# Pool queue: moving the second layer's router loads and the mLSTM gate-weight loads into the attention head loop

A Trainium2 kernel in raw Bass, reviewed for correctness before it was run.

## The reference

~~~python
import jax
import jax.numpy as jnp
from jax import lax
import numpy as np
D_MODEL = 1024
BATCH = 1
SEQ = 256
DEPTH = 2
GRID_W = 64
RMS_EPS = 1e-6
NA_HEADS = 8
NA_HEAD_DIM = 64
NA_WIDTH = NA_HEADS * NA_HEAD_DIM
NA_KR = 8
NA_KC = 16
NA_QC = 16
NA_KCB = 2 * NA_QC
NA_NCB = GRID_W // NA_QC
FN_GROUPS = 8
FN_GROUP_DIM = 64
FN_WIDTH = FN_GROUPS * FN_GROUP_DIM
EVEN_IN = 3 * NA_WIDTH + FN_WIDTH
EVEN_MIX = NA_WIDTH + FN_WIDTH
ML_HEADS = 8
ML_QK_DIM = 64
ML_V_DIM = 128
ML_QK_WIDTH = ML_HEADS * ML_QK_DIM
ML_WIDTH = ML_HEADS * ML_V_DIM
ML_CHUNK = 64
ODD_IN = 2 * ML_QK_WIDTH + 2 * ML_WIDTH + 4 * ML_HEADS
MOE_GROUPS = 4
MOE_EXPERTS_PER_GROUP = 8
MOE_EXPERTS = MOE_GROUPS * MOE_EXPERTS_PER_GROUP
MOE_TOP_K = 2
MOE_FF = 512
MOE_BLOCK = 256
N_EVEN = (DEPTH + 1) // 2
N_ODD = DEPTH // 2
kernel_name = 'hybrid_natten_fnet_mlstm_hmoe_encoder'
def rms_norm(x, gain):
    xf = x.astype(jnp.float32)
    y = xf * lax.rsqrt(jnp.mean(xf * xf, axis=-1, keepdims=True) + RMS_EPS)
    return (y * gain.astype(jnp.float32)).astype(x.dtype)
def neighbourhood_attention(q, k, v, rel_bias):
    B, S, H, dh = q.shape
    rows = S // GRID_W
    kr = min(NA_KR, rows)
    r = jnp.arange(rows)
    row_idx = jnp.clip(r - kr // 2, 0, rows - kr)[:, None] + jnp.arange(kr)[None, :]
    qcol = jnp.arange(GRID_W).reshape(NA_NCB, NA_QC)
    blk_start = jnp.clip(qcol[:, 0] - NA_KC // 2, 0, GRID_W - NA_KCB)
    col_idx = blk_start[:, None] + jnp.arange(NA_KCB)[None, :]
    win_start = jnp.clip(qcol - NA_KC // 2, 0, GRID_W - NA_KC)
    kcol = col_idx[:, None, :]
    col_valid = (kcol >= win_start[..., None]) & (kcol < win_start[..., None] + NA_KC)
    dr = row_idx - r[:, None] + (NA_KR - 1)
    dc = jnp.clip(kcol - qcol[..., None] + (NA_KC - 1), 0, 2 * NA_KC - 2)
    bias = rel_bias.astype(jnp.float32)[:, dr[:, None, None, :, None], dc[None, :, :, None, :]]
    def gather_block(t):
        tg = t.reshape(B, rows, GRID_W, H, dh)
        return jnp.take(jnp.take(tg, row_idx, axis=1), col_idx, axis=3)
    kg = gather_block(k)
    vg = gather_block(v)
    qg = q.reshape(B, rows, NA_NCB, NA_QC, H, dh)
    s = jnp.einsum('brjqhd,brajchd->bhrjqac', qg, kg).astype(jnp.float32) * (dh ** -0.5) + bias[None]
    s = jnp.where(col_valid[:, :, None, :], s, -jnp.inf)
    p = jax.nn.softmax(s.reshape(*s.shape[:-2], kr * NA_KCB), axis=-1).reshape(s.shape)
    o = jnp.einsum('bhrjqac,brajchd->brjqhd', p.astype(v.dtype), vg)
    return o.reshape(B, S, H * dh)
def fourier_mix(u):
    B, S, _ = u.shape
    uf = u.astype(jnp.float32).reshape(B, S, FN_GROUPS, FN_GROUP_DIM)
    z = jnp.fft.fft2(uf, axes=(1, 3), norm='ortho').real
    return z.reshape(B, S, FN_WIDTH).astype(u.dtype)
def even_mixer(xn, w_in, q_gain, k_gain, rel_bias, w_out):
    B, S, _ = xn.shape
    u = xn @ w_in
    q, k, v, ub = jnp.split(u, [NA_WIDTH, 2 * NA_WIDTH, 3 * NA_WIDTH], axis=-1)
    heads = lambda t: t.reshape(B, S, NA_HEADS, NA_HEAD_DIM)
    q = rms_norm(heads(q), q_gain)
    k = rms_norm(heads(k), k_gain)
    a = neighbourhood_attention(q, k, heads(v), rel_bias)
    b = fourier_mix(ub)
    return jnp.concatenate([a, b], axis=-1) @ w_out
def mlstm_chunkwise(q, k, v, log_i, log_f):
    B, H, S, dk = q.shape
    dv = v.shape[-1]
    L = ML_CHUNK
    nc = S // L
    q = q.reshape(B, H, nc, L, dk)
    k = k.reshape(B, H, nc, L, dk)
    v = v.reshape(B, H, nc, L, dv)
    log_i = log_i.reshape(B, H, nc, L)
    b = jnp.cumsum(log_f.reshape(B, H, nc, L), axis=-1)
    g = b[..., -1]
    w_log = g[..., None] - b + log_i
    m_loc = jnp.max(w_log, axis=-1)
    w = jnp.exp(w_log - m_loc[..., None])
    dC = jnp.einsum('bhcl,bhcld,bhcle->bhcde', w, k, v)
    dn = jnp.einsum('bhcl,bhcld->bhcd', w, k)
    def step(carry, xs):
        C, n, m = carry
        g_c, dC_c, dn_c, ml_c = xs
        m_new = jnp.maximum(g_c + m, ml_c)
        a = jnp.exp(g_c + m - m_new)
        c = jnp.exp(ml_c - m_new)
        C_new = a[..., None, None] * C + c[..., None, None] * dC_c
        n_new = a[..., None] * n + c[..., None] * dn_c
        return (C_new, n_new, m_new), (C, n, m)
    init = (jnp.zeros((B, H, dk, dv), jnp.float32), jnp.zeros((B, H, dk), jnp.float32),
            jnp.zeros((B, H), jnp.float32))
    xs = (jnp.moveaxis(g, 2, 0), jnp.moveaxis(dC, 2, 0), jnp.moveaxis(dn, 2, 0), jnp.moveaxis(m_loc, 2, 0))
    _, (C_prev, n_prev, m_prev) = lax.scan(step, init, xs)
    C_prev = jnp.moveaxis(C_prev, 0, 2)
    n_prev = jnp.moveaxis(n_prev, 0, 2)
    m_prev = jnp.moveaxis(m_prev, 0, 2)
    tril = jnp.tril(jnp.ones((L, L), dtype=bool))
    d_log = jnp.where(tril, b[..., :, None] - b[..., None, :] + log_i[..., None, :], -jnp.inf)
    inter_log = b + m_prev[..., None]
    m_out = jnp.maximum(inter_log, jnp.max(d_log, axis=-1))
    d_w = jnp.exp(d_log - m_out[..., None])
    inter_w = jnp.exp(inter_log - m_out)
    s = jnp.einsum('bhcld,bhcsd->bhcls', q, k) * d_w
    num = jnp.einsum('bhcls,bhcse->bhcle', s, v) + inter_w[..., None] * jnp.einsum('bhcld,bhcde->bhcle', q, C_prev)
    den = jnp.sum(s, axis=-1) + inter_w * jnp.einsum('bhcld,bhcd->bhcl', q, n_prev)
    h = num / jnp.maximum(jnp.abs(den), jnp.exp(-m_out))[..., None]
    return h.reshape(B, H, S, dv)
def odd_mixer(xn, w_in, gate_bias, h_gain, w_out):
    B, S, _ = xn.shape
    u = xn @ w_in
    q, k, v, o, gates = jnp.split(
        u, [ML_QK_WIDTH, 2 * ML_QK_WIDTH, 2 * ML_QK_WIDTH + ML_WIDTH, 2 * ML_QK_WIDTH + 2 * ML_WIDTH], axis=-1)
    to_heads = lambda t, d: t.reshape(B, S, ML_HEADS, d).transpose(0, 2, 1, 3).astype(jnp.float32)
    q = to_heads(q, ML_QK_DIM)
    k = to_heads(k, ML_QK_DIM) * (ML_QK_DIM ** -0.5)
    v = to_heads(v, ML_V_DIM)
    gates = (gates.astype(jnp.float32) + gate_bias.astype(jnp.float32)).reshape(B, S, 4, ML_HEADS)
    gates = gates.transpose(2, 0, 3, 1)
    i_fw, f_fw, i_bw, f_bw = gates[0], gates[1], gates[2], gates[3]
    h_fw = mlstm_chunkwise(q, k, v, i_fw, jax.nn.log_sigmoid(f_fw))
    rev = lambda t: jnp.flip(t, axis=2)
    h_bw = rev(mlstm_chunkwise(rev(q), rev(k), rev(v), rev(i_bw), jax.nn.log_sigmoid(rev(f_bw))))
    h = (h_fw + h_bw).transpose(0, 2, 1, 3)
    h = rms_norm(h, h_gain.reshape(ML_HEADS, ML_V_DIM)).reshape(B, S, ML_WIDTH)
    h = h * jax.nn.sigmoid(o.astype(jnp.float32))
    return h.astype(xn.dtype) @ w_out
def hier_route(x2, w_rg, b_rg, w_re, b_re):
    T = x2.shape[0]
    pg = jax.nn.softmax((x2 @ w_rg).astype(jnp.float32) + b_rg.astype(jnp.float32), axis=-1)
    p_top, g_sel = lax.top_k(pg, 1)
    le = ((x2 @ w_re).astype(jnp.float32) + b_re.astype(jnp.float32)).reshape(T, MOE_GROUPS, MOE_EXPERTS_PER_GROUP)
    le_sel = le[jnp.arange(T), g_sel[:, 0]]
    pe = jax.nn.softmax(le_sel, axis=-1)
    v2, i2 = lax.top_k(pe, MOE_TOP_K)
    gate = p_top * v2 / jnp.sum(v2, axis=-1, keepdims=True)
    eid = g_sel * MOE_EXPERTS_PER_GROUP + i2
    return eid.astype(jnp.int32), gate
def expert_mix(x2, eid, gate, w_gate, w_up, w_down):
    T, D = x2.shape
    A = T * MOE_TOP_K
    n_blocks = (A + MOE_EXPERTS * (MOE_BLOCK - 1) + MOE_BLOCK - 1) // MOE_BLOCK
    P = n_blocks * MOE_BLOCK
    flat_e = eid.reshape(-1)
    flat_tok = jnp.broadcast_to(jnp.arange(T, dtype=jnp.int32)[:, None], (T, MOE_TOP_K)).reshape(-1)
    flat_g = gate.reshape(-1)
    order = jnp.argsort(flat_e)
    se, stok, sg = flat_e[order], flat_tok[order], flat_g[order]
    counts = jax.ops.segment_sum(jnp.ones((A,), jnp.int32), flat_e, num_segments=MOE_EXPERTS)
    starts = jnp.cumsum(counts) - counts
    padded = (counts + MOE_BLOCK - 1) // MOE_BLOCK * MOE_BLOCK
    pend = jnp.cumsum(padded)
    pstarts = pend - padded
    dest = pstarts[se] + (jnp.arange(A, dtype=jnp.int32) - starts[se])
    row_tok = jnp.full((P,), T, jnp.int32).at[dest].set(stok)
    row_gate = jnp.zeros((P,), jnp.float32).at[dest].set(sg)
    block_start = jnp.arange(n_blocks, dtype=jnp.int32) * MOE_BLOCK
    block_e = jnp.minimum(jnp.searchsorted(pend, block_start, side='right'), MOE_EXPERTS - 1)
    x_pad = jnp.concatenate([x2, jnp.zeros((1, D), x2.dtype)], axis=0)
    def block_fn(args):
        rows, e = args
        xb = x_pad[rows]
        h = jax.nn.silu(xb @ w_gate[e]) * (xb @ w_up[e])
        return h @ w_down[e]
    y_rows = lax.map(block_fn, (row_tok.reshape(n_blocks, MOE_BLOCK), block_e))
    y = jnp.zeros((T + 1, D), jnp.float32).at[row_tok].add(
        y_rows.reshape(P, D).astype(jnp.float32) * row_gate[:, None])
    return y[:T].astype(x2.dtype)
def hier_moe(xn, w_rg, b_rg, w_re, b_re, w_gate, w_up, w_down):
    B, S, D = xn.shape
    x2 = xn.reshape(B * S, D)
    eid, gate = hier_route(x2, w_rg, b_rg, w_re, b_re)
    return expert_mix(x2, eid, gate, w_gate, w_up, w_down).reshape(B, S, D)
def setup_inputs(seed: int = 0) -> dict:
    key = jax.random.key(seed)
    ks = jax.random.split(key, 21)
    nrm = lambda k, shape, scale: scale * jax.random.normal(k, shape, jnp.float32)
    gate_base = jnp.asarray([0.0, 3.0, 0.0, 3.0], jnp.float32)[None, :, None]
    od_gate_bias = (gate_base + nrm(ks[9], (N_ODD, 4, ML_HEADS), 0.1)).reshape(N_ODD, 4 * ML_HEADS)
    return {
        'x': nrm(ks[0], (BATCH, SEQ, D_MODEL), 1.0),
        'ev_norm': 1.0 + nrm(ks[1], (N_EVEN, D_MODEL), 0.05),
        'ev_w_in': nrm(ks[2], (N_EVEN, D_MODEL, EVEN_IN), D_MODEL ** -0.5),
        'ev_q_gain': 1.0 + nrm(ks[3], (N_EVEN, NA_HEAD_DIM), 0.05),
        'ev_k_gain': 1.0 + nrm(ks[4], (N_EVEN, NA_HEAD_DIM), 0.05),
        'ev_rel_bias': nrm(ks[5], (N_EVEN, NA_HEADS, 2 * NA_KR - 1, 2 * NA_KC - 1), 0.1),
        'ev_w_out': nrm(ks[6], (N_EVEN, EVEN_MIX, D_MODEL), EVEN_MIX ** -0.5),
        'od_norm': 1.0 + nrm(ks[7], (N_ODD, D_MODEL), 0.05),
        'od_w_in': nrm(ks[8], (N_ODD, D_MODEL, ODD_IN), D_MODEL ** -0.5),
        'od_gate_bias': od_gate_bias,
        'od_h_gain': 1.0 + nrm(ks[10], (N_ODD, ML_WIDTH), 0.05),
        'od_w_out': nrm(ks[11], (N_ODD, ML_WIDTH, D_MODEL), ML_WIDTH ** -0.5),
        'moe_norm': 1.0 + nrm(ks[12], (DEPTH, D_MODEL), 0.05),
        'moe_w_rg': nrm(ks[13], (DEPTH, D_MODEL, MOE_GROUPS), D_MODEL ** -0.5),
        'moe_b_rg': nrm(ks[14], (DEPTH, MOE_GROUPS), 0.01),
        'moe_w_re': nrm(ks[15], (DEPTH, D_MODEL, MOE_EXPERTS), D_MODEL ** -0.5),
        'moe_b_re': nrm(ks[16], (DEPTH, MOE_EXPERTS), 0.01),
        'moe_w_gate': nrm(ks[17], (DEPTH, MOE_EXPERTS, D_MODEL, MOE_FF), D_MODEL ** -0.5),
        'moe_w_up': nrm(ks[18], (DEPTH, MOE_EXPERTS, D_MODEL, MOE_FF), D_MODEL ** -0.5),
        'moe_w_down': nrm(ks[19], (DEPTH, MOE_EXPERTS, MOE_FF, D_MODEL), MOE_FF ** -0.5),
    }
def reference(x, ev_norm, ev_w_in, ev_q_gain, ev_k_gain, ev_rel_bias, ev_w_out,
              od_norm, od_w_in, od_gate_bias, od_h_gain, od_w_out,
              moe_norm, moe_w_rg, moe_b_rg, moe_w_re, moe_b_re, moe_w_gate, moe_w_up, moe_w_down):
    for layer in range(DEPTH):
        i = layer // 2
        if layer % 2 == 0:
            x = x + even_mixer(rms_norm(x, ev_norm[i]), ev_w_in[i], ev_q_gain[i], ev_k_gain[i],
                               ev_rel_bias[i], ev_w_out[i])
        else:
            x = x + odd_mixer(rms_norm(x, od_norm[i]), od_w_in[i], od_gate_bias[i], od_h_gain[i], od_w_out[i])
        x = x + hier_moe(rms_norm(x, moe_norm[layer]), moe_w_rg[layer], moe_b_rg[layer], moe_w_re[layer],
                         moe_b_re[layer], moe_w_gate[layer], moe_w_up[layer], moe_w_down[layer])
    return x
_drawn_inputs = setup_inputs
def setup_inputs(seed=0):
    import zlib
    import numpy as np
    out = dict(_drawn_inputs(seed))
    spreads = {}
    factors = {}
    for name, (base, spread) in spreads.items():
        noise = np.random.default_rng([zlib.crc32(name.encode()), seed]).standard_normal(out[name].shape)
        drawn = base * np.exp(spread * noise) if base else spread * noise
        out[name] = jnp.asarray(drawn.astype(out[name].dtype))
    for name, factor in factors.items():
        out[name] = (out[name] * factor).astype(out[name].dtype)
    return out
~~~

## The kernel before

This version passed the check below.

Parts that the change does not touch are left out, as marked.

~~~python
from contextlib import ExitStack
import numpy as np
import concourse.bass as bass
from concourse import mybir
P = 128
F32 = mybir.dt.float32
I32 = mybir.dt.int32
ALU = mybir.AluOpType
ACT = mybir.ActivationFunctionType
AX = mybir.AxisListType.X
ENG = mybir.EngineType
D = 1024
T = 256
TT = T // P
DC = D // P
EPS = 1e-6
GRID_W = 64
HEADS = 8
HP = HEADS // 2
NA_DH = 64
NA_WIN = 16
REL_R, REL_C = 15, 31
REL_SIZE = REL_R * REL_C
BIAS_ROWS = 6
ML_DV = 128
VE = ML_DV + 1
GROUPS, PER_GROUP, FF = 4, 8, 512
EXPERTS = GROUPS * PER_GROUP
ROUTE = GROUPS + EXPERTS
CR = P // 2
QUAD = 4
QUADS = EXPERTS // QUAD
CAP = P // QUAD
MAX_ROUNDS = T // CAP
DN_ROWS = FF // P
COLS = D // QUAD
SLOTS = 11
SLOT = 4096
PIECES = 3 * EXPERTS
LOOP_AT = EXPERTS // 2
STATIC = EXPERTS - 1
APART = (0, STATIC - 1)
NEG = -1e30
G_EV, G_HEADS = 0, DC
G_ROWS = 2 * DC
C_IDENT = 0
C_TRI = C_IDENT + P
C_ONES = C_TRI + P
C_SLOTID = C_ONES + P
C_RANKW = C_SLOTID + T + CAP
C_THR = C_RANKW + EXPERTS
C_COMMON = C_THR + MAX_ROUNDS
HALF = T // 2 + 1
C0_SEQ = 0
EVEN, ODD = HALF // 2 + 1, HALF // 2
# ... lines 56 to 61 left out
QK_SCALE = (1.0, 64 ** -0.5)
# ... lines 63 to 98 left out
AREA = 4128
PLACE = (0, 1, 2, 3, 4, 5, 8, 9, 6, 10, 7)
def build(nc, a, out):
    ctx = ExitStack()
    with ctx:
        def sb(name, width, dt=F32):
            return ctx.enter_context(nc.sbuf_tensor(name, [P, width], dt))
        def sem(name):
            return ctx.enter_context(nc.semaphore(name))
# ... lines 108 to 114 left out
        b_route = sb("b_route", 2 * ROUTE)
        w_gates = sb("w_gates", DC * 32)
        b_gates = sb("b_gates", 32)
        small = sb("small", 96)
        extra_i = sb("items_i", 8, I32)
        psum = ctx.enter_context(nc.psum_tensor("psum", [P, 8, 512], F32))
# ... lines 121 to 155 left out
        ORDER_C = (0, 1, 4, 5, 2, 3)
        BANK_C = (4, 2, 4, 6, 4, 6)
        DENSE = {"A": (0, 1, 2, 3, 8, 9), "C": (8, 9, 10, 0, 1, 2, 7, 8)}
        RING = {"B": tuple(range(SLOTS)), "D": (4, 1, 0, 2, 3, 9, 6, 10, 5, 7, 8)}
# ... lines 160 to 175 left out
        def dense_source(ph, j):
            w_in, w_out, order = ((a["ev_w_in"], a["ev_w_out"], range(4)) if ph == "A"
                                  else (a["od_w_in"], a["od_w_out"], ORDER_C))
            w, b = (w_in, order[j]) if j < len(order) else (w_out, j - len(order))
            rows = "(p c) n -> p c n" if ph == "C" and j < len(order) else "(c p) n -> p c n"
            return w[0, :, b * 512:(b + 1) * 512].rearrange(rows, p=P)
        s_load = {n: sem(f"loaded_{n}") for n in
                  ("x", "x_low", "ident", "cst", "lc0", "lc1", "bias", "qkgain", "gains", "gmoe", "route", "gates")}
        s_first = [sem(f"landed_A_first_part_{k}") for k in range(3)]
        s_hd = sem("two_rows_of_last_down_landed")
# ... lines 186 to 276 left out
        TS = {"T3": slot(6)[:, 0:half_k], "T2": slot(6)[:, half_k:2 * half_k]}
        A = {**carve(area, [("bias", BIAS_ROWS * HEADS * GRID_W), ("st", 160), ("PT2", TT * T)]),
# ... lines 279 to 282 left out
        C = {**carve(area, [("gtok", TT * 32), ("gw", 3 * TT * 16), ("gT", 4 * T), ("F", 2 * T), ("a", 2 * T),
# ... lines 284 to 293 left out
        M = {**carve(area[:, 0:DC * T], [("xT", DC * P), ("GT", TT * P), ("y", COLS), ("sg", P), ("h", P),
# ... lines 295 to 298 left out
        SQ = {0: A["sq"], 1: area[:, DC * T:DC * T + TT * D], 2: C["og"], 3: area[:, DC * T:DC * T + TT * D]}
# ... lines 300 to 310 left out
            if h == 7:
                return A["qk"][:, 0:TT * T]
            return A[f"PT{h % 4}"]
        TS["T4"] = A["AB"]
        lo, hi = (slice(k * half_k, (k + 1) * half_k) for k in range(2))
        w_u, w_v = dense_slot("A", 3), dense_slot("A", 2)
        TS["T1"] = w_v[:, lo]
        XS = [A["mixT"][:, k * DC // 2 * P:(k + 1) * DC // 2 * P].rearrange("p (c n) -> p c n", c=DC // 2) for k in range(4)]
        r1_low = A["PT1"]
        AB = A["AB"].rearrange("p (c n) -> p c n", c=4)
        seqdft = A["lcst"][:, C0_SEQ:C0_CH]
        u_sum, u_diff = A["PT1"], A["PT0"]
        chdft = A["lcst"][:, C0_CH:C0_MASK].rearrange("p (j n) -> p j n", j=3)
        namask = A["lcst"][:, C0_MASK:C0_SIZE]
        ve = C["ve"].rearrange("p (t h e) -> p t h e", t=TT, h=HEADS)
        og = C["og"].rearrange("p (t n) -> p t n", t=TT)
        qkT_c = C["qkT"].rearrange("p (c t) -> p c t", c=8)
        w_g0, w_g1, w_v0, w_v1 = (dense_slot("C", j) for j in range(2, 6))
        TC3 = C["free"]
        XC = [C["h"][:, k * 512:(k + 1) * 512].rearrange("p (c n) -> p c n", c=DC // 2) for k in (1, 0, 2, 3)]
        xc_lo = [xnT_of(2)[:, 0:DC // 2, t * P:(t + 1) * P] for t in range(TT)]
        xc_hi = [xnT_of(2)[:, DC // 2:DC, t * P:(t + 1) * P] for t in range(TT)]
        W_c = [C[f"W{h}"] for h in range(HEADS)]
        h_c = C["h"].rearrange("p (t n) -> p t n", t=TT)
        fw_c = C["fw"].rearrange("p (b t n) -> p b t n", b=2, t=TT)
        g4_c = C["g4"].rearrange("p (t j r n) -> p t j r n", t=TT, j=4, r=4)
        gtok = C["gtok"].rearrange("p (t n) -> p t n", t=TT)
        gw = C["gw"].rearrange("p (j t d h) -> p j t d h", j=3, t=TT, d=2)
        gT = C["gT"].rearrange("p (j t) -> p j t", j=4)
        F_c = C["F"].rearrange("p (d t) -> p d t", d=2)
        a_c = C["a"].rearrange("p (d t) -> p d t", d=2)
        nM = C["nM"].rearrange("p (d t) -> p d t", d=2)
        E_c = C["E"].rearrange("p (d t) -> p d t", d=2)
        aT = C["aT"].rearrange("p (k d t h) -> p k d t h", k=2, d=2, t=TT)
        mixT_c = C["mixT"].rearrange("p (c t) -> p c t", c=DC)
        def h_stats(o, h):
            return C["st"][:, o:o + 2 * HEADS].rearrange("p (t h) -> p t h", t=TT)[:, :, h]
        mlmask = C["lcst"][:, C1_MASK:C1_SEL]
        sel_c = C["lcst"][:, C1_SEL:C1_SIZE].rearrange("p (h n) -> p h n", h=HEADS)
        L3 = M["L"].rearrange("p (t n) -> p t n", t=TT)
        Ss_m = M["Ss"].rearrange("p (t e s) -> p t e s", t=TT, e=QUAD)
        Gs_m = M["Gs"].rearrange("p (t g s) -> p t g s", t=TT, g=QUAD)
        xT_m = M["xT"].rearrange("p (c s) -> p c s", c=DC)
        hT_m = M["hT"].rearrange("p (k s) -> p k s", k=DN_ROWS)
        h_m = M["h"].rearrange("p (n k) -> p k n", k=DN_ROWS)
        rk3 = M["rank"].rearrange("p (t e) -> p t e", t=TT)
        G3 = M["G"].rearrange("p (t e) -> p t e", t=TT)
        def acc(g):
            return bank(g).rearrange("p (t n) -> p t n", t=TT), x3[:, :, g * COLS:(g + 1) * COLS]
        def x_by_rows(g):
            q = COLS // DC
            return x3.rearrange("p t (c q) -> p t q c", c=DC)[:, :, g * q:(g + 1) * q, :]
        def acc_and_x(l, g):
            if l == 1:
                return acc(g)
            return bank(g).rearrange("p (t q c) -> p t q c", t=TT, c=DC), x_by_rows(g)
        block = ctx.enter_context(nc.Block())
        @block.sync
        def _(sp):
            sp.dma_start(ident, a["c_common"][:, C_IDENT:C_TRI]).then_inc(s_load["ident"], 16)
            sp.dma_start(x_in[:, 0], a["x"][0, 0:P, :]).then_inc(s_load["x"], 16)
            for j in range(n_a):
                dst = dense_slot("A", j).rearrange("p (c n) -> p c n", c=DC)
                if j == 0:
                    src = dense_source("A", j)
                    for k in range(3):
                        sp.dma_start(dst[:, 2 * k:2 * k + 2], src[:, 2 * k:2 * k + 2]).then_inc(s_first[k], 16)
                    sp.dma_start(x_in[:, 1], a["x"][0, P:2 * P, :]).then_inc(s_load["x_low"], 16)
                    sp.dma_start(dst[:, 6:DC], src[:, 6:DC]).then_inc(arrived["A", 0][0], 16)
                    continue
                sp.dma_start(dst, dense_source("A", j)).then_inc(arrived["A", j][0], 16)
                if j == 3:
                    sp.dma_start(cst[:, C_TRI:C_COMMON], a["c_common"][:, C_TRI:C_COMMON]).then_inc(s_load["cst"], 16)
            def load(l, kind, e, to):
                name, rows = (("moe_w_gate", DC), ("moe_w_up", DC), ("moe_w_down", DN_ROWS))[kind]
                return sp.dma_start(to.rearrange("p (e f) -> p e f", e=1),
                                    a[name][l, bass.ds(e, 1)].rearrange("e (p r) f -> p e (r f)", r=rows))
            def expert_piece(ph, l, n):
                p, kind = divmod(n, 3)
                if n == SLOTS:
                    rows = a["moe_w_down"][l, p].rearrange("(p r) f -> p r f", r=DN_ROWS)
                    to = piece_slot(ph, n).rearrange("p (r f) -> p r f", r=DN_ROWS)
                    sp.wait_ge(s_gh[ph], 1)
                    sp.dma_start(to[:, DN_ROWS // 2:], rows[:, DN_ROWS // 2:]).then_inc(arrived[ph, n][0], 16)
                    sp.wait_ge(used[ph], 1)
                    sp.dma_start(to[:, 0:DN_ROWS // 2], rows[:, 0:DN_ROWS // 2]).then_inc(arrived[ph, n][0], 16)
                    return
                if n == PIECES - 1:
                    rows = a["moe_w_down"][l, p - 1].rearrange("(p r) f -> p r f", r=DN_ROWS)
                    to = piece_slot(ph, n).rearrange("p (r f) -> p r f", r=DN_ROWS)
                    sp.dma_start(to[:, 0:2], rows[:, 0:2]).then_inc(s_hd, 16)
                    sp.dma_start(to[:, 2:3], rows[:, 2:3]).then_inc(s_h3, 16)
                    sp.dma_start(to[:, 3:4], rows[:, 3:4]).then_inc(arrived[ph, n][0], 16)
                    return
                load(l, kind, p if p < LOOP_AT else p - 1, piece_slot(ph, n)).then_inc(arrived[ph, n][0], 16)
            def last_and_more(ph, l):
                s = ms[l]
                n0 = 3 * LOOP_AT
                sp.wait_ge(used[ph], n0 + 3 - SLOTS)
                sp.wait_ge(s["rounds"], l + 1)
                extra = sp.value_load(extra_i[0:1, l:l + 1], min_val=0, max_val=EXPERTS * (MAX_ROUNDS - 1))
                with sp.Fori(0, extra + 1) as i:
                    e = sp.snap((i + STATIC) % EXPERTS)
                    sp.wait_ge(s["more_slots"], i + 1)
                    sp.sem_inc(s_free, 1)
                    for kind in range(3):
                        load(l, kind, e, piece_slot(ph, n0 + kind)).then_inc(s["more_landed"], 16)
            for n in range(PIECES):
                if n // 3 == LOOP_AT:
                    if n % 3 == 0:
                        last_and_more("B", 0)
                    continue
                if n < 2:
                    sp.wait_ge(used["A"], n + 1)
                elif n < 4:
                    sp.wait_ge(s_pp, 7)
                elif n == 4:
                    sp.wait_ge(s_qms, 1)
                elif n == 5:
                    sp.wait_ge(s_sc, HP)
                    sp.wait_ge(s_f2, 2)
                elif n == 6:
                    sp.wait_ge(s_ssq, 2)
                    sp.wait_ge(s_xTp, 4)
                    sp.wait_ge(s_xd, 2)
                elif n == 7:
                    sp.wait_ge(s_o, HP)
                elif n < 10:
                    sp.wait_ge(s_proj["A"], 2 if n == 8 else 4)
                elif n == 10:
                    sp.wait_ge(s_proj["A"], 4)
                elif n > SLOTS:
                    sp.wait_ge(used["B"], n - SLOTS + 1)
                expert_piece("B", 0, n)
            for j in range(n_c):
                if j < 6:
                    sp.wait_ge(used["B"], PIECES - SLOTS + 1 + j)
                elif j == 6:
                    sp.wait_ge(used["B"], PIECES)
                else:
                    sp.wait_ge(used["C"], 1)
                sp.dma_start(dense_slot("C", j).rearrange("p (c n) -> p c n", c=DC),
                             dense_source("C", j)).then_inc(arrived["C", j][0], 16)
            for n in range(PIECES):
                if n // 3 == LOOP_AT:
                    if n % 3 == 0:
                        last_and_more("D", 1)
                    continue
                if n == 0:
                    sp.wait_ge(s_dl, HEADS)
                    sp.wait_ge(s_pp, 16)
                elif n == 1:
                    sp.wait_ge(s_pp, 17)
                elif n < 4:
                    sp.wait_ge(s_pp, 19 if n == 2 else 21)
                elif n == 4:
                    sp.wait_ge(s_st, HEADS // 2)
                elif n == 5:
                    sp.wait_ge(s_nu, HEADS // 2)
                elif n == 6:
                    sp.wait_ge(s_nu, HEADS)
                    sp.wait_ge(s_hb, 2 * HEADS)
                elif n == 7:
                    sp.wait_ge(s_nu, HEADS)
                elif n == 8:
                    sp.wait_ge(s_hn, 2 * HEADS)
                    sp.wait_ge(s_hTp, HEADS)
                elif n < 11:
                    sp.wait_ge(s_proj["C"], 2 if n == 9 else 4)
                elif n > SLOTS:
                    sp.wait_ge(used["D"], n - SLOTS + 1)
                expert_piece("D", 1, n)
            for g in (0, 2):
                sp.wait_ge(ms[1]["final_v"], 2 * TT + g // 2 + 1)
                sp.dma_start(out[0].rearrange("(t p) d -> p t d", p=P)[:, :, g * COLS:(g + 1) * COLS],
                             acc(g)[1]).then_inc(s_out, 16)
            sp.wait_ge(s_out, 64)
        @block.gpsimd
        def _(pool):
            def bcast(row, n):
                return row.rearrange("(o n) -> o n", o=1).broadcast_to([P, n])
            pool.wait_ge(s_load["x"], 16)
            pool.wait_ge(s_load["x_low"], 16)
            for t in range(TT):
                pool.tensor_copy(x3[:, t].rearrange("p (c q) -> p c q", c=DC),
                                 x_in[:, t].rearrange("p (q c) -> p c q", c=DC)).then_inc(s_xd, 1)
            pool.wait_ge(*arrived["A", 3])
            for r in range(2):
                for k in range(BIAS_ROWS):
                    base = (k + 5 - r) * REL_C + (REL_C // 2 - (GRID_W - 1))
                    src = bass.AP(tensor=a["ev_rel_bias"].tensor, offset=base,
                                  ap=[[1, GRID_W], [REL_SIZE, HEADS], [1, GRID_W]])
                    pool.dma_start(bias_a[GRID_W * r:GRID_W * (r + 1), k], src).then_inc(s_load["bias"], 16)
            pool.wait_ge(s_load["bias"], 16 * 2 * BIAS_ROWS)
            pool.wait_ge(s_load["lc0"], 16)
            every = A["bias"].rearrange("p (n k) -> p n k", k=GRID_W)
            pool.tensor_tensor(every, every, namask.unsqueeze(1).broadcast_to([P, BIAS_ROWS * HEADS, GRID_W]),
                               ALU.add).then_inc(s_biasm, 1)
            route = w_route[:, 0:2 * DC * ROUTE].rearrange("p (l c n) -> p l c n", l=2, c=DC)
            pool.memset(w_route[:, 2 * DC * ROUTE:], 0.0).then_inc(s_rw, 1)
            for l in range(2):
                pool.dma_start(route[:, l, :, 0:GROUPS],
                               a["moe_w_rg"][l].rearrange("(p c) n -> p c n", p=P)).then_inc(s_load["route"], 16)
                pool.dma_start(route[:, l, :, GROUPS:ROUTE],
                               a["moe_w_re"][l].rearrange("(p c) n -> p c n", p=P)).then_inc(s_load["route"], 16)
                pool.dma_start(b_route[:, l * ROUTE:l * ROUTE + GROUPS],
                               bcast(a["moe_b_rg"][l], GROUPS)).then_inc(s_load["route"], 16)
                pool.dma_start(b_route[:, l * ROUTE + GROUPS:(l + 1) * ROUTE],
                               bcast(a["moe_b_re"][l], EXPERTS)).then_inc(s_load["route"], 16)
            pool.dma_start(w_gates[:, :].rearrange("p (c n) -> p c n", c=DC),
                           a["od_w_in"][0, :, 3072:3104].rearrange("(p c) n -> p c n", p=P)).then_inc(s_load["gates"], 16)
            pool.dma_start(b_gates[:, :], bcast(a["od_gate_bias"][0], 32)).then_inc(s_load["gates"], 16)
            pool.wait_ge(s_ua["A"], 3)
            pool.wait_ge(s_uv["A"], 4)
            pool.tensor_tensor(u_sum, u_block(0, 3), u_block(1, 3), ALU.add).then_inc(s_ud, 1)
            pool.tensor_tensor(u_diff, u_block(0, 3), u_block(1, 3), ALU.subtract).then_inc(s_ud, 1)
            for h in range(HEADS):
                pool.wait_ge(s_rl, h + 1)
                for t in range(TT):
                    pool.tensor_scalar(P_a[:, h % 4, t], P_a[:, h % 4, t],
                                       A["st"][:, 64 + 2 * h + t:65 + 2 * h + t], None, ALU.mult).then_inc(s_pn, 1)
            pool.wait_ge(s_load["route"], 128)
            pool.wait_ge(s_load["gmoe"], 32)
            each = w_route[:, 0:2 * DC * ROUTE].rearrange("p (k n) -> p k n", n=ROUTE)
            pool.tensor_tensor(each, each, g_dealt[:, 0:2 * DC].unsqueeze(2).broadcast_to([P, 2 * DC, ROUTE]),
                               ALU.mult).then_inc(s_rw, 1)
            pool.wait_ge(used["B"], PIECES)
            pool.dma_start(C["lcst"], a["c_layer1"]).then_inc(s_load["lc1"], 16)
            pool.wait_ge(s_pp, 10)
            pool.wait_ge(s_ts, 7)
            pool.tensor_tensor(w_g1[:, lo], w_g1[:, hi], w_g1[:, lo], ALU.subtract).then_inc(s_cg, 1)
            pool.wait_ge(*arrived["C", 5])
            pool.wait_ge(s_pp, 11)
            pool.tensor_tensor(TC3, w_v1[:, hi], w_v1[:, lo], ALU.subtract).then_inc(s_cg, 1)
            pool.wait_ge(*arrived["C", 4])
            pool.wait_ge(s_cg, 2)
            pool.tensor_tensor(w_v1[:, lo], TC3, w_v0[:, lo], ALU.add).then_inc(s_cg, 1)
            pool.wait_ge(s_pp, 15)
            pool.wait_ge(s_ts, 8)
            pool.tensor_tensor(w_v1[:, lo], w_v1[:, hi], w_v1[:, lo], ALU.subtract).then_inc(s_cg, 1)
        @block.scalar
        def _(act):
            act.dma_start(g_rows[G_EV:G_EV + DC, :], a["ev_norm"].rearrange("l (c p) -> (l c) p", p=P)).then_inc(s_load["gains"], 16)
            act.dma_start(g_rows[G_HEADS:G_HEADS + DC, :], a["od_h_gain"].rearrange("l (c p) -> (l c) p", p=P)).then_inc(s_load["gains"], 16)
            act.dma_start(g_dealt[:, 0:2 * DC].rearrange("p (l c) -> p l c", l=2),
                          a["moe_norm"].rearrange("l (p c) -> p l c", c=DC)).then_inc(s_load["gmoe"], 16)
            act.dma_start(g_dealt[:, 2 * DC:3 * DC].rearrange("p (l c) -> p l c", l=1),
                          a["od_norm"].rearrange("l (p c) -> p l c", c=DC)).then_inc(s_load["gmoe"], 16)
            def norm(n):
                sq = SQ[n]
                for t in range(TT):
                    if n == 0:
                        act.wait_ge(s_load["x_low" if t else "x"], 16)
                    else:
                        act.wait_ge(s_x, TT * n - 1 + t)
                    nc.scalar.activation(sq[:, t * D:(t + 1) * D], (x3 if n else x_in)[:, t], ACT.Square,
                                         accum_out=small[:, 8 + t:9 + t]).then_inc(s_ssq, 1)
                if n % 2:
                    act.wait_ge(s_load["gmoe"], 32)
                    for p in (2, 3):
                        act.wait_ge(s_xTp, 4 * n + p + 1)
                        nc.scalar.copy(xnT_of(n)[:, 2 * p:2 * p + 2, :],
                                       bank(p).rearrange("p (c t) -> p c t", c=2)).then_inc(s_xTa, 1)
                act.wait_ge(s_ms, n + 1)
                nc.scalar.activation(small[:, 12:14], small[:, 10:12], ACT.Sqrt).then_inc(s_rt, 1)
                if n % 2:
                    nc.scalar.activation(small[:, 81:82], ones[:, 0:1], ACT.Exp)
                act.wait_ge(s_rs, n + 1)
            def inv_rms(t):
                return small[:, 14 + t:15 + t]
            def inv_square(t):
                return small[:, 16 + t:17 + t]
            def moe(ph, l):
                s = ms[l]
                norm(2 * l + 1)
                act.wait_ge(s["gsub"], l + 1)
                nc.scalar.activation(M["st"][:, 0:8], M["st"][:, 0:8], ACT.Exp).then_inc(s["gexp"], 1)
                act.wait_ge(s["esub"], l + 1)
                nc.scalar.activation(M["st"][:, 20:22], M["st"][:, 20:22], ACT.Exp).then_inc(s["eexp"], 1)
                def copy_chunks(q):
                    act.wait_ge(s["disp"], 2 * (QUADS * l + q) + 2)
                    for c in range(DC // 2):
                        nc.scalar.activation(xT_m[:, c], bank(6)[:, c * P:(c + 1) * P], ACT.Copy,
                                             scale=g_moe[l][:, c:c + 1]).then_inc(s["xT_a"], 1)
                def last_and_more():
                    act.wait_ge(s["rounds"], l + 1)
                    extra = act.value_load(extra_i[0:1, l:l + 1], min_val=0, max_val=EXPERTS * (MAX_ROUNDS - 1))
                    with act.Fori(0, extra + 1) as i:
                        act.wait_ge(s["more_pe"], i * 4 + 1)
                        for c in range(DC):
                            nc.scalar.activation(xT_m[:, c, 0:CAP], bank(6)[:, c * CAP:(c + 1) * CAP], ACT.Copy,
                                                 scale=g_moe[l][:, c:c + 1]).then_inc(s["more_act"], 1)
                        act.wait_ge(s["more_pe"], i * 4 + 3)
                        nc.scalar.activation(M["sg"], bank(4)[:, 0:P], ACT.Silu).then_inc(s["more_act"], 1)
                        nc.scalar.copy(M["GT"], bank(6)[:, 0:T]).then_inc(s["more_act"], 1)
                        act.wait_ge(s["more_pe"], i * 4 + 4)
                        nc.scalar.copy(M["y"], bank(5)[:, 0:COLS]).then_inc(s["more_act"], 1)
                for e in range(STATIC):
                    if e == LOOP_AT:
                        last_and_more()
                    if e in (0, LOOP_AT):
                        copy_chunks(e // QUAD)
                    act.wait_ge(used[ph], 3 * place(e) + (1 if e == STATIC - 1 else 2))
                    nc.scalar.activation(M["sg"], bank(4)[:, 0:P], ACT.Silu).then_inc(s["silu"], 1)
                    act.wait_ge(s["gtp"], STATIC * l + e + 1)
                    nc.scalar.copy(M["GT"], bank(6)[:, 0:T]).then_inc(s["gtc"], 1)
                    if e % QUAD == QUAD - 1 and e + 1 != LOOP_AT:
                        copy_chunks((e + 1) // QUAD)
                    act.wait_ge(used[ph], 3 * place(e) + 3)
                    nc.scalar.copy(M["y"], bank(5)[:, 0:COLS]).then_inc(s["y"], 1)
                act.wait_ge(s["done"], l + 1)
                for part in range(TT if l == 0 else 1):
                    for g in (1, 3):
                        total_g, x_g = acc_and_x(l, g)
                        if l == 0:
                            total_g, x_g = total_g[:, part], x_g[:, part]
                        nc.scalar.copy(x_g, total_g).then_inc(s["final_a"], 1)
            norm(0)
            for k, name in enumerate(("ev_q_gain", "ev_k_gain")):
                for half in range(2):
                    act.dma_start(small[64 * half:64 * half + 64, k:k + 1],
                                  a[name].rearrange("o d -> d o")).then_inc(s_load["qkgain"], 16)
            for b in range(2):
                act.wait_ge(used["A"], b + 1)
                nc.scalar.activation(u_block(0, b), mbank(2 * b), ACT.Copy,
                                     scale=inv_rms(0)).then_inc(s_ua["A"], 1)
                if b == 0:
                    act.dma_start(A["lcst"], a["c_layer0"]).then_inc(s_load["lc0"], 16)
                if b == 1:
                    act.wait_ge(s_ua["A"], 2)
                    act.wait_ge(s_uv["A"], 2)
                    nc.scalar.activation(A["sq"].rearrange("p (t n) -> p t n", t=TT), qk_a,
                                         ACT.Square).then_inc(s_qsq, 1)
                    act.wait_ge(s_qms, 1)
                    nc.scalar.activation(A["st"][:, 0:32], A["st"][:, 0:32], ACT.Sqrt).then_inc(s_qrt, 1)
            act.wait_ge(s_pp, 1)
            nc.scalar.activation(u_block(0, 2), bank(0), ACT.Copy, scale=inv_rms(0)).then_inc(s_r1, 1)
            nc.scalar.activation(r1_low, bank(0), ACT.Copy, scale=inv_rms(1)).then_inc(s_r1, 1)
            act.wait_ge(s_pp, 4)
            nc.scalar.activation(u_block(0, 3), bank(0), ACT.Copy, scale=inv_rms(0)).then_inc(s_ua["A"], 1)
            def exp_scores(h):
                act.wait_ge(s_mx, h + 1)
                for t in range(TT):
                    nc.scalar.activation(P_a[:, h % 4, t], P_a[:, h % 4, t], ACT.Exp,
                                         bias=A["st"][:, 80 + 2 * h + t:81 + 2 * h + t],
                                         accum_out=A["st"][:, 100 + 2 * h + t:101 + 2 * h + t]).then_inc(s_ex, 1)
            def copy_f1(c):
                act.wait_ge(s_f1, c + 1)
                nc.scalar.copy(AB[:, c, 0:2 * HALF], mbank(6 + c % 2)[:, 0:2 * HALF]).then_inc(s_f1c, 1)
            def copy_probsT(h):
                act.wait_ge(s_pT, h + 1)
                if h >= 4:
                    act.wait_ge(s_pv, h // 2 - 1)
                nc.scalar.copy(PT_a(h).rearrange("p (g j) -> p g j", j=GRID_W)[:, :, ::-1],
                               mbank(4 + h % 2).rearrange("p (g j) -> p g j", j=GRID_W)).then_inc(s_pTc, 1)
            copy_f1(0)
            copy_f1(1)
            copy_f1(2)
            exp_scores(0)
            copy_f1(3)
            exp_scores(1)
            exp_scores(2)
            copy_probsT(0)
            exp_scores(3)
            copy_probsT(1)
            exp_scores(4)
            copy_probsT(2)
            exp_scores(5)
            copy_probsT(3)
            exp_scores(6)
            copy_probsT(4)
            exp_scores(7)
            copy_probsT(5)
            copy_probsT(6)
            copy_probsT(7)
            act.wait_ge(s_load["cst"], 16)
            nc.scalar.activation(small[:, 80:81], ones[:, 0:1], ACT.Sqrt)
            moe("B", 0)
            norm(2)
            def copy_u(j):
                act.wait_ge(used["C"], j + 1)
                b = ORDER_C[j]
                src = mbank(BANK_C[j])
                nc.scalar.activation(qkT_c[:, 4 * b:4 * b + 2, :], src.rearrange("p (c t) -> p c t", c=2), ACT.Copy,
                                     scale=QK_SCALE[b]).then_inc(s_ua["C"], 1)
            copy_u(0)
            act.wait_ge(s_gab, 1)
            nc.scalar.activation(gw[:, 1], gw[:, 0], ACT.Exp, scale=-1.0).then_inc(s_gex, 1)
            act.wait_ge(s_gp1, 1)
            nc.scalar.activation(gw[:, 1], gw[:, 1], ACT.Ln).then_inc(s_gln, 1)
            copy_u(1)
            def decay_exp(h):
                act.wait_ge(s_dl, h + 1)
                nc.scalar.activation(W_c[h], W_c[h], ACT.Exp).then_inc(s_w, 1)
            act.wait_ge(s_pp, 8)
            nc.scalar.activation(og[:, 0, 512:1024], bank(0), ACT.Copy, scale=inv_rms(0)).then_inc(s_r1, 1)
            nc.scalar.activation(og[:, 1, 0:512], bank(0), ACT.Copy, scale=inv_rms(1)).then_inc(s_r1, 1)
            act.wait_ge(s_em, 1)
            nc.scalar.activation(E_c, F_c, ACT.Exp).then_inc(s_eme, 1)
            for h in range(4):
                decay_exp(h)
            act.wait_ge(s_pp, 13)
            act.wait_ge(s_r2, 1)
            p1 = bank(0).rearrange("p (h e) -> p h e", h=4)
            nc.scalar.activation(ve[:, 0, 4:8, 0:ML_DV], p1, ACT.Copy, scale=inv_square(0)).then_inc(s_r1, 1)
            nc.scalar.activation(ve[:, 1, 0:4, 0:ML_DV], p1, ACT.Copy, scale=inv_square(1)).then_inc(s_r1, 1)
            for h in range(4, HEADS):
                decay_exp(h)
            def sigmoid(k, n):
                act.wait_ge(s_cd, n)
                part = og[:, :, k * 512:(k + 1) * 512]
                nc.scalar.activation(part, part, ACT.Sigmoid).then_inc(s_og, 1)
            sigmoid(0, 5)
            def forward(h):
                act.wait_ge(s_rd, h + 1)
                if h >= 2:
                    act.wait_ge(s_hb, 2 * (h - 1))
                for t in range(TT):
                    nc.scalar.activation(fw_c[:, h % 2, t], bank(0)[:, t * VE:t * VE + ML_DV], ACT.Copy,
# ... lines 730 to 766 left out
        def _(dve):
            V = nc.vector
# ... lines 769 to 1125 left out
            dve.wait_ge(s_gt, 1)
            dve.wait_ge(s_load["gates"], 32)
            for t in range(TT):
                V.scalar_tensor_tensor(gtok[:, t], mbank(6)[:, t * 32:(t + 1) * 32], inv_rms(t), b_gates[:, :],
                                       ALU.mult, ALU.add).then_inc(dvc, 1)
            join(2)
# ... lines 1132 to 1190 left out
            SEG = ((0, 0, 0, 0, T), (T, 1, 1, 0, T), (2 * T, 1, 0, 0, P), (2 * T + P, 0, 1, P, P))
# ... lines 1192 to 1277 left out
        def _(pe):
# ... lines 1279 to 1328 left out
            def moe(ph, l):
# ... lines 1330 to 1373 left out
                ORDER_R = (*range(DC // 2, DC), *range(DC // 2))
# ... lines 1375 to 1636 left out
            x_T(2)
            pe.wait_ge(s_load["gates"], 32)
            wg = w_gates[:, :].rearrange("p (c n) -> p c n", c=DC)
            def qk_block(j, b0, chunk0=None, midway=None):
                pe.wait_ge(*arrived["C", j])
# ... lines 1642 to 1796 left out
_INS = ['x', 'ev_norm', 'ev_w_in', 'ev_q_gain', 'ev_k_gain', 'ev_rel_bias', 'ev_w_out',
        'od_norm', 'od_w_in', 'od_gate_bias', 'od_h_gain', 'od_w_out',
        'moe_norm', 'moe_w_rg', 'moe_b_rg', 'moe_w_re', 'moe_b_re', 'moe_w_gate', 'moe_w_up', 'moe_w_down']
def kernel(**inputs):
# ... lines 1801 to 1808 left out
    for name, arr in given.items():
        arrays[f"in_{name}"] = arr
        args[name] = nc.dram_tensor(f"in_{name}", arr.shape, _mybir.dt.from_np(arr.dtype), kind="ExternalInput").ap()
    out = nc.dram_tensor("out_0", (1, T, D), _mybir.dt.float32, kind="ExternalOutput").ap()
# ... lines 1813 to 1816 left out
~~~

## The change

The Pool queue loaded the router weights of both layers and the gate weights of the odd layer before starting its Fourier and attention work. The change issues only layer 0's router loads at that point, through a helper `route_loads(l)`. Layer 1's router tables and the `w_gates`/`b_gates` tables are needed much later, so their loads go into the per-head normalisation loop, where they overlap with the attention phase and leave the early DMA bandwidth to the dense weights.

~~~diff
--- before.py
+++ after.py
@@ -507,26 +507,29 @@
             pool.tensor_tensor(every, every, namask.unsqueeze(1).broadcast_to([P, BIAS_ROWS * HEADS, GRID_W]),
                                ALU.add).then_inc(s_biasm, 1)
             route = w_route[:, 0:2 * DC * ROUTE].rearrange("p (l c n) -> p l c n", l=2, c=DC)
             pool.memset(w_route[:, 2 * DC * ROUTE:], 0.0).then_inc(s_rw, 1)
-            for l in range(2):
+            def route_loads(l):
                 pool.dma_start(route[:, l, :, 0:GROUPS],
                                a["moe_w_rg"][l].rearrange("(p c) n -> p c n", p=P)).then_inc(s_load["route"], 16)
                 pool.dma_start(route[:, l, :, GROUPS:ROUTE],
                                a["moe_w_re"][l].rearrange("(p c) n -> p c n", p=P)).then_inc(s_load["route"], 16)
                 pool.dma_start(b_route[:, l * ROUTE:l * ROUTE + GROUPS],
                                bcast(a["moe_b_rg"][l], GROUPS)).then_inc(s_load["route"], 16)
                 pool.dma_start(b_route[:, l * ROUTE + GROUPS:(l + 1) * ROUTE],
                                bcast(a["moe_b_re"][l], EXPERTS)).then_inc(s_load["route"], 16)
-            pool.dma_start(w_gates[:, :].rearrange("p (c n) -> p c n", c=DC),
-                           a["od_w_in"][0, :, 3072:3104].rearrange("(p c) n -> p c n", p=P)).then_inc(s_load["gates"], 16)
-            pool.dma_start(b_gates[:, :], bcast(a["od_gate_bias"][0], 32)).then_inc(s_load["gates"], 16)
+            route_loads(0)
             pool.wait_ge(s_ua["A"], 3)
             pool.wait_ge(s_uv["A"], 4)
             pool.tensor_tensor(u_sum, u_block(0, 3), u_block(1, 3), ALU.add).then_inc(s_ud, 1)
             pool.tensor_tensor(u_diff, u_block(0, 3), u_block(1, 3), ALU.subtract).then_inc(s_ud, 1)
             for h in range(HEADS):
                 pool.wait_ge(s_rl, h + 1)
+                if h == 4:
+                    route_loads(1)
+                pool.dma_start(w_gates[:, :].rearrange("p (c n) -> p c n", c=DC),
+                               a["od_w_in"][0, :, 3072:3104].rearrange("(p c) n -> p c n", p=P)).then_inc(s_load["gates"], 16)
+                pool.dma_start(b_gates[:, :], bcast(a["od_gate_bias"][0], 32)).then_inc(s_load["gates"], 16)
                 for t in range(TT):
                     pool.tensor_scalar(P_a[:, h % 4, t], P_a[:, h % 4, t],
                                        A["st"][:, 64 + 2 * h + t:65 + 2 * h + t], None, ALU.mult).then_inc(s_pn, 1)
             pool.wait_ge(s_load["route"], 128)
~~~

## The check

The check is the build for the chip, then a run in the instruction-level simulator with its race detector on. The run must end, and the outputs must be finite and agree with the reference within bounds. The ways it can end:

A. it passes
B. a data race: two accesses to the same memory (SBUF, PSUM or DRAM) that nothing orders, a PSUM bank conflict among them
C. a semaphore race: a wait that different increments can meet, or an increment or clear that is not ordered with a wait and can change what the wait sees
D. deadlock or hang: instructions wait on each other for ever, whether the build finds the cycle, the simulator stops, or the run times out
E. NaN or inf turns up in an output or on the way
F. wrong values: finite, but they differ from the reference by more than the check allows
G. a read of memory that was never written or still holds another tile's data, or an access out of bounds
H. the build refuses the kernel: no space, an operand or instruction that the hardware rules do not allow, or a check of the builder such as low-precision accumulation
I. the chip stops the program with an error

## The review, before the run

**Router loads.** `route_loads(0)` issues four DMAs and `route_loads(1)`, under `if h == 4`, issues four more. Each adds 16, so `s_load["route"]` still totals 128. `pool.wait_ge(s_load["route"], 128)` stands after the loop and needs all eight. The in-place multiply of `each` by `g_dealt` therefore still sees both layers landed. The destinations are disjoint: `route[:, l, ...]` and separate `b_route` ranges. The memset covers only `w_route[:, 2 * DC * ROUTE:]`. Safe.

**Deadlock.** The moved DMAs sit behind `pool.wait_ge(s_rl, h + 1)`, which the Pool stream already waited on. The waits on `gates` shown are in DVE and PE code of the odd layer, long after the head loop. No new cycle appears.

**Shapes and access patterns.** The DMA expressions for `w_gates` and `b_gates` are unchanged and passed before. Nothing new is refused at build. Every write carries the same bytes, so values and NaN are not the concern.

**Gate loads: the place that deserves the least trust.** The two `pool.dma_start` calls for `w_gates` and `b_gates` are at the level of the `for h in range(HEADS)` body, not inside `if h == 4`. They run on all eight trips:

- `w_gates` is written 8 times and `b_gates` 8 times, 16 DMAs in all.
- `s_load["gates"]` reaches 16 × 16 = 256, where the old version stopped at 32.
- The shown consumers still use `dve.wait_ge(s_load["gates"], 32)` and `pe.wait_ge(s_load["gates"], 32)`.

Take h = 0 and h = 1. Trip 0 starts a DMA into all of `w_gates`. Pool then does two `tensor_scalar` operations, waits for `s_rl >= 2`, and starts another DMA into the same bytes. Nothing between them waits on `s_load["gates"]`. The `s_rl` signal concerns the attention scores and carries no knowledge of that DMA's completion.

Sharing the Pool queue does not help. The Trainium skill's page "DMA: Bandwidth & Descriptors" says that DMAs on one engine and queue may complete their writes out of order, and that only the completion semaphore orders them. The kernel elsewhere follows this: `s_first[k]`, `x` and `x_low`, and `s_hd` and `s_h3` are separate semaphores for transfers on one SP queue. So trip 1's write and trip 0's write to `w_gates` are an unordered write-write pair, repeated on later trips and again for `b_gates`.

**The reader side is also broken.** A threshold of 32 is the total of two DMAs, not of sixteen. Taken alone, it could be two `w_gates` copies with no `b_gates`, or the first pair with fourteen writes outstanding. PE's reads through `wg` and DVE's read of `b_gates[:, :]` are then unordered with the later writes. Taken alone, a threshold of 32 can also be met by different increments.

**Which comes first.** The overlapping writes meet at h = 1 in layer 0's attention. The waits at 32 are reached only in the odd layer, after a whole MoE phase. A detector working in execution order reports the memory conflict first. If it treated one queue's DMAs as ordered, or checked semaphores separately, a semaphore race might lead. That the data are identical and would have landed long before use does not provide the missing order.

**Rest of the loop.** The `s_pn` increments and the `P_a` accesses are unchanged. `u_sum` and `u_diff` keep their waits.

Chances: A 4%, B 64%, C 27%, D 1%, E 0.5%, F 1%, G 1%, H 1%, I 0.5%.

Forecast: B

## The result

The version failed with a data race.

~~~text
RaceCondition: Single-core race (core 0)
WRITE(w_gates) without proper synchronization with prior op WRITE(w_gates) that updates loaded_gates to 16, but this WRITE only waited on loaded_gates >= 0. Both are SDMA packets (numbered per (queue, engine) ring, over the whole run, in the order their producers registered them): prior is packets on SWDGE queue 0 (qPoolDynamic) engines 0,1,2,3,4,5,6,7,8,9,10,11,12,13,14,15 (#16 on engine 0); current is packets on SWDGE queue 0 (qPoolDynamic) engines 0,1,2,3,4,5,6,7,8,9,10,11,12,13,14,15 (#18 on engine 0): same ring (engine 0), but no packet from #16 up to (not including) #18 carries DMB or WB [cut]
Prior Instruction I-576 :  PL DMACopy wait:S[inv_sum_ready]>=1 out=[dt.float32@w_gates_set:[[256, 128], [32, 8], [1, 32]]] in=[dt.float32@in_od_w_in_set+3072:[[3104, 1024], [1, 1], [1, 32]]] queue=qPoolDynamic mode=Copy oob_is_err=True cce_op=AluOpType.bypass single_packet=False ant_dge_precooked=False  update:S[loaded_gates]+=16
Current Instruction I-581 :  PL DMACopy wait:S[inv_sum_ready]>=2 out=[dt.float32@w_gates_set:[[256, 128], [32, 8], [1, 32]]] in=[dt.float32@in_od_w_in_set+3072:[[3104, 1024], [1, 1], [1, 32]]] queue=qPoolDynamic mode=Copy oob_is_err=True cce_op=AluOpType.bypass single_packet=False ant_dge_precooked=False  update:S[loaded_gates]+=16
~~~

## The repair

A later version passed the same check. Against the failing version:

~~~diff
--- before.py
+++ after.py
@@ -518,23 +518,23 @@
                 pool.dma_start(b_route[:, l * ROUTE + GROUPS:(l + 1) * ROUTE],
                                bcast(a["moe_b_re"][l], EXPERTS)).then_inc(s_load["route"], 16)
             route_loads(0)
             pool.wait_ge(s_ua["A"], 3)
             pool.wait_ge(s_uv["A"], 4)
             pool.tensor_tensor(u_sum, u_block(0, 3), u_block(1, 3), ALU.add).then_inc(s_ud, 1)
             pool.tensor_tensor(u_diff, u_block(0, 3), u_block(1, 3), ALU.subtract).then_inc(s_ud, 1)
             for h in range(HEADS):
                 pool.wait_ge(s_rl, h + 1)
-                if h == 4:
+                if h == 6:
                     route_loads(1)
-                pool.dma_start(w_gates[:, :].rearrange("p (c n) -> p c n", c=DC),
-                               a["od_w_in"][0, :, 3072:3104].rearrange("(p c) n -> p c n", p=P)).then_inc(s_load["gates"], 16)
-                pool.dma_start(b_gates[:, :], bcast(a["od_gate_bias"][0], 32)).then_inc(s_load["gates"], 16)
+                    pool.dma_start(w_gates[:, :].rearrange("p (c n) -> p c n", c=DC),
+                                   a["od_w_in"][0, :, 3072:3104].rearrange("(p c) n -> p c n", p=P)).then_inc(s_load["gates"], 16)
+                    pool.dma_start(b_gates[:, :], bcast(a["od_gate_bias"][0], 32)).then_inc(s_load["gates"], 16)
                 for t in range(TT):
                     pool.tensor_scalar(P_a[:, h % 4, t], P_a[:, h % 4, t],
                                        A["st"][:, 64 + 2 * h + t:65 + 2 * h + t], None, ALU.mult).then_inc(s_pn, 1)
             pool.wait_ge(s_load["route"], 128)
             pool.wait_ge(s_load["gmoe"], 32)
             each = w_route[:, 0:2 * DC * ROUTE].rearrange("p (k n) -> p k n", n=ROUTE)
             pool.tensor_tensor(each, each, g_dealt[:, 0:2 * DC].unsqueeze(2).broadcast_to([P, 2 * DC, ROUTE]),
                                ALU.mult).then_inc(s_rw, 1)
             pool.wait_ge(used["B"], PIECES)
~~~

## Why

**The fault.** The change moved the gate loads from straight-line code into `for h in range(HEADS):`. Only `route_loads(1)` went under `if h == 4:`. The two `pool.dma_start` calls for `w_gates` and `b_gates` stand at the level of the loop body, so they are issued on all eight trips. That makes 16 DMAs, with 8 writes of the whole of `w_gates` and 8 of the whole of `b_gates`. `s_load["gates"]` would reach 256 instead of 32.

**How the message comes about.** Each trip begins with `pool.wait_ge(s_rl, h + 1)`.

- The prior instruction carries `wait:S[inv_sum_ready]>=1` and the current one `>=2`. Those values match h = 0 and h = 1, so `inv_sum_ready` is `s_rl`.
- Trip 0's `w_gates` DMA is the first to raise `loaded_gates`, and the message says it updates it to 16. Trip 0's `b_gates` DMA follows.
- Trip 1 issues a second `w_gates` DMA with the same destination, `[[256, 128], [32, 8], [1, 32]]`. No Pool line between the two waits on `s_load["gates"]`, hence "only waited on loaded_gates >= 0".
- The `s_rl` wait says nothing about whether the first DMA has landed.

Both transfers run on the same Pool queue and the same rings. The tool does not accept that as an order: it reports "same ring (engine 0), but no packet from #16 up to (not including) #18 carries DMB or WB". The two writes to `w_gates` are therefore unordered, and the run stops at the first such pair.

**A second consequence.** The consumers keep `dve.wait_ge(s_load["gates"], 32)` and `pe.wait_ge(s_load["gates"], 32)`. With 16 DMAs on that semaphore, 32 would prove neither that `b_gates` had landed nor that the later writes had finished. The tool output shown does not reach that point, so what it would report there is not run.

**The repair.** The lines that remove the fault are the two `dma_start` calls indented under the `if`. Each table is then written once, so there is no second write to order. `s_load["gates"]` totals 2 × 16 = 32, which is exactly what both consumers wait for. This is a cure and not a silencing, because the duplicate transfers are gone and the waits mean completion again.

Moving the branch from `h == 4` to `h == 6` has no visible part in the cure. Either test is true on exactly one trip, and both come before `pool.wait_ge(s_load["route"], 128)`. It only shifts when the loads are issued. `route_loads` is the same function in both versions; its two calls issue eight DMAs, for a total of 128.

**What is not settled.** The repaired run contains both edits, so the indentation alone with `h == 4` is not run. The code shown gives no reason why it should fail.

## On a chip

Wrong values are unlikely on a chip: every repeated DMA copies the same bytes from `od_w_in` and `od_gate_bias`, and the readers come a whole MoE phase later. The missing order is real all the same, because the Trainium skill's page "DMA: Bandwidth & Descriptors" says that DMAs on one queue are not ordered in their writes without a completion wait. The certain cost is 14 needless DMAs during attention; this rests on the code and that page, and nothing shown ran it on a chip.

## The review in hindsight

The review found the fault and forecast the right letter. The deciding step was to read the indentation and count: "They run on all eight trips". It then took h = 0 and h = 1 and checked what stood between the two writes: "Nothing between them waits on `s_load["gates"]`". The tool names that same pair of writes.

It also ranked the two candidate failures by time. The overlapping writes occur in layer 0's attention, while the waits at 32 come only in the odd layer. That is why B stood above C, and the result agrees.

One supporting argument is weak. "The kernel elsewhere follows this" cites separate semaphores for transfers on one queue, but those transfers go to different destinations, so they say nothing about ordering two writes to the same bytes. The kernel also shares one semaphore between DMAs, as with `s_load["route"]` and the two parts of the piece at `n == SLOTS`. The conclusion did not need this argument.

## What to carry to other kernels

When a one-time load is moved into a loop, read its indentation and multiply its DMAs by the trips. Compare the semaphore's new total with every wait on it: a wait of 32 is the total of 2 loads, not of 16. Two DMAs into the same bytes need the first one to be known complete before the second is issued, for example by a wait on its full completion, directly or through a chain of semaphores, even on one queue and even when the data are identical. A wait on a semaphore that compute instructions raise, such as `s_rl`, does not provide it unless the engine that raises it already knew of the first DMA's completion.
